# A change to a kernel

A Trainium2 kernel in Tile for eight cores. Each change is traced through the code before it is run; then its result is given, and at the end why.

## The inputs

From the reference program:

~~~python
D_MODEL = 1024
BATCH = 1
SEQ = 512
DEPTH = 1
CHUNK = 64
SSD_DIM = D_MODEL
SSD_HEAD_DIM = 64
SSD_HEADS = SSD_DIM // SSD_HEAD_DIM
SSD_NGROUPS = 2
SSD_STATE = 128
SSD_CONV = 4
POOL_DIM = D_MODEL
POOL_WINDOWS = (2, 4, 8, 16)
POOL_GROUPS = len(POOL_WINDOWS)
POOL_GROUP_DIM = POOL_DIM // POOL_GROUPS
MIX_DIM = SSD_DIM + POOL_DIM
CONV_DIM = SSD_DIM + 2 * SSD_NGROUPS * SSD_STATE
IN_DIM = SSD_DIM + CONV_DIM + SSD_HEADS + POOL_DIM
D_FF = 2816
NORM_EPS = 1e-6
kernel_name = "hybrid_ssd_pool_macaron_block"
_drawn_inputs = setup_float32
def setup_float32(seed: int = 0) -> dict:
    key = jax.random.key(0)
    ks = jax.random.split(key, 24)
    f32 = jnp.float32
    def nrm(k, shape, scale):
        return jax.random.normal(k, shape, f32) * scale
    def gain(k, shape):
        return 1.0 + 0.05 * jax.random.normal(k, shape, f32)
    L = DEPTH
    dt0 = jnp.exp(jax.random.uniform(ks[9], (L, SSD_HEADS), f32) * (math.log(0.1) - math.log(1e-3)) + math.log(1e-3))
    dt_bias = dt0 + jnp.log(-jnp.expm1(-dt0))
    return {
        "x": jax.random.normal(ks[0], (BATCH, SEQ, D_MODEL), f32),
        "ffn1_norm": gain(ks[1], (L, D_MODEL)),
        "ffn1_w_gate": nrm(ks[2], (L, D_MODEL, D_FF), D_MODEL ** -0.5),
        "ffn1_w_up": nrm(ks[3], (L, D_MODEL, D_FF), D_MODEL ** -0.5),
        "ffn1_w_down": nrm(ks[4], (L, D_FF, D_MODEL), D_FF ** -0.5),
        "mix_norm": gain(ks[5], (L, D_MODEL)),
        "w_in": nrm(ks[6], (L, D_MODEL, IN_DIM), D_MODEL ** -0.5),
        "conv_w": nrm(ks[7], (L, SSD_CONV, CONV_DIM), SSD_CONV ** -0.5),
        "conv_b": nrm(ks[8], (L, CONV_DIM), 0.02),
        "dt_bias": dt_bias,
        "a_log": jnp.log(jax.random.uniform(ks[10], (L, SSD_HEADS), f32, 1.0, 16.0)),
        "d_skip": gain(ks[11], (L, SSD_HEADS)),
        "ssd_norm": gain(ks[12], (L, SSD_DIM)),
        "pool_w": nrm(ks[13], (L, POOL_GROUPS, POOL_GROUP_DIM, POOL_GROUP_DIM), POOL_GROUP_DIM ** -0.5),
        "pool_scale": gain(ks[14], (L, POOL_DIM)),
        "w_out": nrm(ks[15], (L, MIX_DIM, D_MODEL), MIX_DIM ** -0.5),
        "ffn2_norm": gain(ks[16], (L, D_MODEL)),
        "ffn2_w_gate": nrm(ks[17], (L, D_MODEL, D_FF), D_MODEL ** -0.5),
        "ffn2_w_up": nrm(ks[18], (L, D_MODEL, D_FF), D_MODEL ** -0.5),
        "ffn2_w_down": nrm(ks[19], (L, D_FF, D_MODEL), D_FF ** -0.5),
        "final_norm": gain(ks[20], (D_MODEL,)),
    }
def setup_float32(seed=0):
    import zlib
    import numpy as np
    out = dict(_drawn_inputs(seed))
    spreads = {}
    factors = {'conv_b': 4.047, 'ffn2_norm': 3.817}
    for name, (base, spread) in spreads.items():
        noise = np.random.default_rng([zlib.crc32(name.encode()), seed]).standard_normal(out[name].shape)
        drawn = base * np.exp(spread * noise) if base else spread * noise
        out[name] = __import__('jax').numpy.asarray(drawn.astype(out[name].dtype))
    for name, factor in factors.items():
        out[name] = (out[name] * factor).astype(out[name].dtype)
    return out
def setup_inputs():
    return {k: jnp.asarray(v).astype(jnp.bfloat16) for k, v in setup_float32(0).items()}
~~~

## The kernel

This version passes the check below.

~~~python
import numpy as np
import ml_dtypes
import concourse.bass as bass
from concourse import mybir
AF = mybir.ActivationFunctionType
ALU = mybir.AluOpType
AX = mybir.AxisListType
BF = mybir.dt.bfloat16
F32 = mybir.dt.float32
GROUPS = [list(range(8))]
NH = 2
S = 512
D = 1024
TH = S // NH
T = TH // 8
Q = 128 // T
DW = D // Q
KQ = DW // 128
NT = TH // 128
NB = TH // 64
FF = 352
FT = [(0, 128), (128, 128), (256, 96)]
EPS = 1e-6
def input_shard_spec():
    ax = ("core_a", "core_b", "hbm")
    return {
        "ffn1_w_gate": (None, None, ax),
        "ffn1_w_up": (None, None, ax),
        "ffn1_w_down": (None, ax, None),
        "ffn2_w_gate": (None, None, ax),
        "ffn2_w_up": (None, None, ax),
        "ffn2_w_down": (None, ax, None),
        "dt_bias": (None, ax),
        "a_log": (None, ax),
        "d_skip": (None, ax),
    }
def _consts():
    p = np.arange(128)
    ident = (p[:, None] == p[None, :]).astype(np.float32)
    sel0 = 0.25 * ((p[:, None] % 16) == np.arange(16)[None, :])
    pair = (p[:, None] % T) == (p[None, :] % T)
    mask = np.where(p[None, :] >= p[:, None], 0.0, -1e30)
    tri = p[None, :] >= p[:, None]
    rest = np.concatenate([sel0, pair, mask, tri], axis=1)
    bands = np.zeros((4, 128, 272), np.float32)
    for g, w in enumerate((2, 4, 8, 16)):
        d = p[None, :] - p[:, None]
        inwin = (d >= 0) & (d < w)
        bands[g, :, 0:128] = inwin / np.minimum(p + 1, w)[None, :] - ident
        bands[g, :, 128:256] = inwin / w - ident
        tp = np.arange(16)
        dp = tp[None, :] + 128 - p[:, None]
        bands[g, :, 256:272] = (dp < w) / w
    b = ml_dtypes.bfloat16
    return ident.astype(b), rest.astype(b), bands.astype(b)
def kernel(tc, ins, outs):
    nc = tc.nc
    id_np, rest_np, bands_np = _consts()
    c_id = nc.inline_tensor(id_np, "c_id")
    c_rest = nc.inline_tensor(rest_np, "c_rest")
    c_bands = nc.inline_tensor(bands_np, "c_bands")
    out = outs[0]
    x = ins["x"][0]
    with (
        tc.sbuf_pool(name="w", bufs=1) as wp,
        tc.sbuf_pool(name="work", bufs=2) as kp,
        tc.psum_pool(name="mm", bufs=4) as pm,
        tc.psum_pool(name="sm", bufs=2) as psm,
        tc.psum_pool(name="pxp", bufs=1) as pxp,
        tc.psum_pool(name="pyp", bufs=1) as pyp_,
    ):
        def W(shape, dt, name, tag=None):
            return wp.tile(shape, dt, name=name, tag=tag or name)
        def K(shape, dt, tag, bufs=2):
            return kp.tile(shape, dt, name=tag, tag=tag, bufs=bufs)
        def PM():
            return pm.tile([128, 512], F32, name="mm", tag="mm")
        def PS():
            return psm.tile([128, 512], F32, name="sm", tag="sm")
        def PX():
            return pxp.tile([128, 512], F32, name="px", tag="px")
        DATA = mybir.DependencyInfo(mybir.DependencyClass.Sync, mybir.DependencyReason.DATA)
        pid = nc.sync.partition_id()
        grp = pid // 4
        pg = pid // 2
        dma = nc.sync.dma_start
        chain = []
        def cdma(depth=2, **kw):
            d = nc.sync.dma_start(**kw)
            if len(chain) >= depth:
                tc.add_manual_dep(d.ins, chain[-depth].name, DATA, reason="pace loads")
            chain.append(d.ins)
            return d
        def kview(ap):
            return ap.rearrange("(k p) c -> p k c", p=128)
        xt = [W([128, D], BF, f"xt{i}") for i in range(4)]
        wg1 = W([128, 8, FF], BF, "wg1")
        wu1 = W([128, 8, FF], BF, "wu1")
        wgv = kview(ins["ffn1_w_gate"][0])
        wuv = kview(ins["ffn1_w_up"][0])
        ident = W([128, 128], BF, "ident")
        prm0 = W([8, 128], BF, "prm0")
        prm = W([47, 128], BF, "prm")
        rest = W([128, 400], BF, "rest")
        nc.scalar.dma_start(out=ident[:], in_=c_id[:, :])
        nc.scalar.dma_start(out=prm0[:], in_=ins["ffn1_norm"][0].rearrange("(k p) -> k p", p=128))
        for i in range(2):
            dma(out=xt[i][:], in_=x[i * 128:(i + 1) * 128, :])
        for k in (0, 4):
            dma(out=wg1[:, k:k + 4], in_=wgv[:, k:k + 4])
        dma(out=wu1[:], in_=wuv[:])
        for i in range(2, 4):
            dma(out=xt[i][:], in_=x[i * 128:(i + 1) * 128, :])
        nc.scalar.dma_start(out=rest[:], in_=c_rest[:, :])
        wd1 = W([128, 3, D], BF, "wd1")
        dma(out=wd1[:, 0:2, :], in_=ins["ffn1_w_down"][0][0:256, :].rearrange("(j p) d -> p j d", p=128))
        dma(out=wd1[0:96, 2, :], in_=ins["ffn1_w_down"][0][256:352, :])
        for n, nm in enumerate(("mix_norm", "ffn2_norm", "ssd_norm", "pool_scale")):
            dma(out=prm[n * 8:(n + 1) * 8, :], in_=ins[nm][0].rearrange("(k p) -> k p", p=128))
        xres = [W([128, DW], BF, f"xres{h}") for h in range(NH)]
        for h in range(NH):
            for q in range(Q):
                dma(out=xres[h][q * T:(q + 1) * T, :],
                    in_=x[bass.ds(pid * T + h * TH, T), q * DW:(q + 1) * DW])
        wiv = kview(ins["w_in"][0])
        offs = {"B": 2048 + grp * 128, "C": 2304 + grp * 128, "x": 1024 + pid * 128,
                "z": pid * 128, "u": 2576 + pid * 128}
        win = {nm: W([128, 8, 130 if nm == "u" else 128], BF, f"win{nm}") for nm in offs}
        hv = W([128, 2, 2], BF, "hv")
        dsk = W([128, 1], BF, "dsk")
        for nm in ("u", "B", "C", "x", "z"):
            cdma(out=win[nm][:, :, 0:128], in_=wiv[:, :, bass.ds(offs[nm], 128)])
            if nm == "u":
                cdma(out=win["u"][:, :, 128:130], in_=wiv[:, :, bass.ds(2560 + pid * 2, 2)])
                for n, pn in enumerate(("dt_bias", "a_log")):
                    dma(out=hv[:, n, :], in_=ins[pn][0:1, :].to_broadcast([128, 2]))
                for hh in range(2):
                    dma(out=dsk[hh * 64:(hh + 1) * 64, :], in_=ins["d_skip"][0:1, hh:hh + 1].to_broadcast([64, 1]))
        coff = {"x": pid * 128, "B": 1024 + grp * 128, "C": 1280 + grp * 128}
        for n, nm in enumerate(("x", "B", "C")):
            dma(out=prm[32 + n * 4:36 + n * 4, :], in_=ins["conv_w"][0][:, bass.ds(coff[nm], 128)])
            dma(out=prm[44 + n:45 + n, :], in_=ins["conv_b"][0:1, bass.ds(coff[nm], 128)])
        band = W([128, 272], BF, "band")
        dma(out=band[:], in_=c_bands[bass.ds(pg, 1), :, :].rearrange("o p c -> p (o c)"))
        wpool = W([128, 8, 256], BF, "wpool")
        pwv = ins["pool_w"][0].rearrange("g (k p) d -> p (g k) d", p=128)
        for c in range(2):
            cdma(out=wpool[:, c * 4:(c + 1) * 4], in_=pwv[:, c * 4:(c + 1) * 4])
        wo = W([128, 16, D], BF, "wo")
        wov = kview(ins["w_out"][0])
        for c in (4, 5, 6, 7, 0, 1, 2, 3):
            cdma(out=wo[:, c * 2:(c + 1) * 2, :], in_=wov[:, c * 2:(c + 1) * 2, :])
        wg2 = W([128, 8, FF], BF, "wg2")
        wu2 = W([128, 8, FF], BF, "wu2")
        wgv2 = kview(ins["ffn2_w_gate"][0])
        wuv2 = kview(ins["ffn2_w_up"][0])
        for k in (0, 4):
            cdma(out=wg2[:, k:k + 4], in_=wgv2[:, k:k + 4])
            cdma(out=wu2[:, k:k + 4], in_=wuv2[:, k:k + 4])
        wd2 = W([128, 3, D], BF, "wd2")
        cdma(out=wd2[:, 0:2, :], in_=ins["ffn2_w_down"][0][0:256, :].rearrange("(j p) d -> p j d", p=128))
        cdma(out=wd2[0:96, 2, :], in_=ins["ffn2_w_down"][0][256:352, :])
        gf = W([128, DW], BF, "gf")
        for q in range(Q):
            cdma(out=gf[q * T:(q + 1) * T, :],
                 in_=ins["final_norm"][q * DW:(q + 1) * DW].unsqueeze(0).to_broadcast([T, DW]))
        ident32 = W([128, 128], BF, "ident32")
        nc.gpsimd.tensor_scalar(ident32[:], ident[:], 32.0, None, ALU.mult)
        identf = W([128, 128], F32, "identf")
        nc.gpsimd.tensor_copy(identf[:], ident[:])
        onesf = W([128, 128], F32, "onesf")
        nc.gpsimd.memset(onesf[:], 1.0)
        ones_bf = W([128, 128], BF, "ones_bf")
        nc.gpsimd.memset(ones_bf[:], 1.0)
        sel = W([128, NT, Q, 128], BF, "sel")
        nc.gpsimd.memset(sel[:], 0.0)
        pre = {}
        act = {}
        for nm in ("x", "B", "C"):
            pre[nm] = W([128, 3 + S], BF, f"pre{nm}")
            nc.gpsimd.memset(pre[nm][:, 0:3], 0.0)
            act[nm] = W([128, S], BF, f"act{nm}")
        for i in range(NT):
            for q in range(Q):
                nc.gpsimd.tensor_copy(sel[:, i, q, q * T + i * 16:q * T + i * 16 + 16], rest[:, 0:16])
        pair = W([128, 128], F32, "pair")
        nc.gpsimd.tensor_copy(pair[:], rest[:, 16:144])
        trif = W([128, 128], F32, "trif")
        nc.gpsimd.tensor_copy(trif[:], rest[:, 272:400])
        maskp = rest[:, 144:272]
        cv = W([128, 55], F32, "cv")
        def load_cols(src, n, c0):
            pt = PS()[:, 0:n]
            nc.tensor.matmul(pt, lhsT=src[:], rhs=ident[0:n, 0:n], start=True, stop=True)
            nc.vector.tensor_copy(cv[:, c0:c0 + n], pt)
        load_cols(prm0, 8, 0)
        g1, gm, g3, gs, gp = (cv[:, 8 * n:8 * n + 8] for n in range(5))
        cwc = lambda n, k: cv[:, 40 + n * 4 + k:41 + n * 4 + k]
        cbc = lambda n: cv[:, 52 + n:53 + n]
        I32 = mybir.dt.int32
        def rsqrt(src, shape, mul, add):
            v = nc.vector
            n = "_".join(map(str, shape[1:]))
            nx = K(shape, F32, f"rq_nx{n}")
            xx = K(shape, F32, f"rq_xx{n}")
            y = K(shape, F32, f"rq_y{n}")
            t = K(shape, F32, f"rq_t{n}")
            v.tensor_scalar(xx[:], src, mul, add, ALU.mult, ALU.add)
            v.tensor_scalar(t[:].bitcast(I32), xx[:].bitcast(I32), 1, None, ALU.logical_shift_right)
            v.tensor_scalar(nx[:], xx[:], -0.5, None, ALU.mult)
            v.tensor_scalar(y[:].bitcast(I32), t[:].bitcast(I32), -1, 0x5f3759df, ALU.mult, ALU.add)
            for _ in range(3):
                if shape[1:] == [1]:
                    v.scalar_tensor_tensor(t[:], y[:], nx[:], y[:], ALU.mult, ALU.mult)
                else:
                    v.tensor_tensor(t[:], y[:], y[:], ALU.mult)
                    v.tensor_tensor(t[:], t[:], nx[:], ALU.mult)
                v.scalar_tensor_tensor(y[:], t[:], 1.5, y[:], ALU.add, ALU.mult)
            return y
        xnT = [W([128, 8, TH], BF, f"xnT{h}") for h in range(NH)]
        def stage0(i):
            h, il = divmod(i, NT)
            junk = K([128, D], BF, "junk", 1)
            ss = K([128, 1], F32, "ss")
            nc.scalar.activation(junk[:], xt[i][:], AF.Square, accum_out=ss[:])
            r = rsqrt(ss[:], [128, 1], 1.0, D * EPS)
            dg = K([128, 128], BF, "dg")
            nc.vector.tensor_scalar(dg[:], ident32[:], r[:], None, ALU.mult)
            for hf in range(2):
                pt = PM().rearrange("p (k t) -> p k t", k=4)
                for k in range(4):
                    kt = hf * 4 + k
                    nc.tensor.matmul(pt[:, k, :], lhsT=xt[i][:, kt * 128:(kt + 1) * 128], rhs=dg[:],
                                     start=True, stop=True)
                nc.vector.tensor_tensor(
                    xnT[h][:, hf * 4:(hf + 1) * 4, il * 128:(il + 1) * 128], pt,
                    g1[:, hf * 4:(hf + 1) * 4].unsqueeze(2).to_broadcast([128, 4, 128]), ALU.mult)
        dest = {}
        for h in range(NH):
            for f in "ab":
                for i in range(NT):
                    dest[f"rb{f}{h}{i}"] = W([128, D], BF, f"rb{f}{h}{i}")
            for f in "mf":
                dest[f"ha{f}{h}"] = W([128, 8, 8 * T], BF, f"ha{f}{h}")
            dest[f"pr{h}"] = W([128, 8, T], BF, f"pr{h}")
            dest[f"yr{h}"] = W([128, 8, T], BF, f"yr{h}")
            dest[f"oa{h}"] = W([128, 8, DW], BF, f"oa{h}")
        turn = [0]
        def exchange(fn_kind, pairs, pat):
            sem = cc.sems[turn[0] % len(cc.sems)]
            turn[0] += 1
            inc = 0
            for dst, src in pairs:
                inc += cc.remote_dma_broadcast_einops(dst[:], src[:], remote_sem=sem, **{fn_kind: pat})
            cc.wait_inc(sem, inc, acquire=[dst[:] for dst, _ in pairs])
        def gate_up(rhs_of, wg, wu, korder=False):
            banks = []
            def mm(j, gu, k):
                f0, fs = FT[j]
                w = (wg, wu)[gu]
                nc.tensor.matmul(banks[j][0:fs, gu * TH:(gu + 1) * TH], lhsT=w[:, k, f0:f0 + fs], rhs=rhs_of(k),
                                 start=(k == 0), stop=(k == 7), skip_group_check=True)
            hid = []
            def evac(j):
                f0, fs = FT[j]
                pgt, put = banks[j][0:fs, 0:TH], banks[j][0:fs, TH:2 * TH]
                th = K([128, TH], BF, "th", 3)
                nc.scalar.activation(th[0:fs], pgt, AF.Tanh, scale=0.5)
                sg = K([128, TH], BF, "sg", 3)
                nc.vector.scalar_tensor_tensor(sg[0:fs], th[0:fs], 1.0, pgt, ALU.add, ALU.mult)
                hj = K([128, TH], BF, f"hid{j}")
                pm3 = lambda a: a.rearrange("f (s i a) -> f s i a", s=8, i=NT)
                nc.vector.tensor_tensor(hj[0:fs].rearrange("f (i s a) -> f s i a", s=8, i=NT),
                                        pm3(sg[0:fs]), pm3(put), ALU.mult)
                hid.append(hj)
            if korder:
                banks = [PM() for _ in range(3)]
                for gu in range(2):
                    for j in range(3):
                        for k in range(8):
                            mm(j, gu, k)
                        if gu:
                            evac(j)
            else:
                for j in range(3):
                    banks.append(PM())
                    for gu in range(2):
                        for k in range(8):
                            mm(j, gu, k)
                    evac(j)
            return hid
        def down(hid, wd, f, h):
            pairs = []
            for i in range(NT):
                pb = K([128, D], BF, "pb", 3)
                for n in range(2):
                    pd = PM()
                    for j, (f0, fs) in enumerate(FT):
                        nc.tensor.matmul(pd[:], lhsT=hid[j][0:fs, i * 128:(i + 1) * 128],
                                         rhs=wd[0:fs, j, n * 512:(n + 1) * 512], start=(j == 0), stop=(j == 2))
                    if n == 0:
                        nc.scalar.copy(pb[:, 0:512], pd[:])
                    else:
                        nc.vector.tensor_copy(pb[:, 512:1024], pd[:])
                pairs.append((dest[f"rb{f}{h}{i}"], pb))
            exchange("rearrange", pairs, "R (S a) f -> S (R a) f")
            return [d for d, _ in pairs]
        def reduce_x(rb, residuals):
            px = PX()[:, 0:DW]
            for n, rr in enumerate(residuals):
                nc.tensor.matmul(px, lhsT=ident[:], rhs=rr, start=(n == 0), stop=False, skip_group_check=True)
            for i in range(NT):
                for q in range(Q):
                    nc.tensor.matmul(px, lhsT=sel[:, i, q, :], rhs=rb[i][:, q * DW:(q + 1) * DW],
                                     start=False, stop=(i == NT - 1 and q == Q - 1), skip_group_check=True)
            return px
        def row_rstd(px):
            junk = K([128, DW], BF, "junk2", 1)
            ss = K([128, 1], F32, "ss2")
            nc.scalar.activation(junk[:], px, AF.Square, accum_out=ss[:])
            pt = PS()
            nc.tensor.matmul(pt[:, 0:1], lhsT=pair[:], rhs=ss[:], start=True, stop=True)
            return rsqrt(pt[:, 0:1], [128, 1], 1.0, D * EPS)
        def norm_gather(px, g, name):
            xb = W([128, DW], BF, f"xb{name}", f"xb{name[1]}")
            nc.vector.tensor_copy(xb[:], px)
            r = row_rstd(px)
            dg = K([128, 128], BF, "dg2")
            nc.vector.tensor_scalar(dg[:], ident32[:], r[:], None, ALU.mult)
            pt = PS()[:, 0:KQ * 128].rearrange("p (k q t) -> p k q t", k=KQ, q=Q)
            for k in range(KQ):
                nc.tensor.matmul(pt[:, k, :, :], lhsT=xb[:, k * 128:(k + 1) * 128], rhs=dg[:], start=True, stop=True)
            hs = K([128, 8 * T], BF, "hs")
            hsv = hs.rearrange("p (q k t) -> p k q t", q=Q, k=KQ)
            gv = g.rearrange("p (q k) -> p k q", q=Q)
            for k in range(KQ):
                nc.vector.tensor_tensor(hsv[:, k], pt[:, k], gv[:, k].unsqueeze(2).to_broadcast([128, Q, T]), ALU.mult)
            ha = dest[f"ha{name}"]
            exchange("repeat", [(ha, hs)], "R p f -> S p R f")
            lo = W([128, DW], BF, f"xlo{name}", f"xlo{name[1]}")
            nc.vector.tensor_tensor(lo[:], px, xb[:], ALU.subtract)
            return xb, lo, ha.rearrange("p r (k t) -> p r k t", k=8)
        Aneg = W([128, 2], F32, "Aneg")
        cdiag = W([128, 3, 4, 128], BF, "cdiag")
        cbh = W([128, 3], F32, "cbh")
        gsh = W([128, 8], F32, "gsh")
        dskf = W([128, 1], F32, "dskf")
        Ddiag = W([128, 128], BF, "Ddiag")
        def params():
            load_cols(prm, 47, 8)
            nc.scalar.activation(Aneg[:], hv[:, 1, :], AF.Exp)
            nc.vector.tensor_scalar(Aneg[:], Aneg[:], -1.0, None, ALU.mult)
            nc.vector.tensor_scalar(cbh[:], cv[:, 52:55], 0.5, None, ALU.mult)
            nc.vector.tensor_scalar(gsh[:], gs, 0.5, None, ALU.mult)
            nc.vector.tensor_copy(dskf[:], dsk[:])
            for n in range(3):
                for k in range(4):
                    nc.gpsimd.tensor_scalar(cdiag[:, n, k, :], ident[:], cwc(n, k), 0.5, ALU.mult, ALU.mult)
            nc.gpsimd.tensor_scalar(Ddiag[:], ident[:], dskf[:], None, ALU.mult)
        usb = [W([128, 128], BF, f"usb{i}") for i in range(4)]
        sz = [W([128, TH], BF, f"sz{h}") for h in range(NH)]
        dts = W([128, 4, 2], F32, "dts")
        dA = W([128, 4, 2], F32, "dA")
        ncs = W([128, 4, 2], F32, "ncs")
        Xd = W([128, 4, 128], BF, "Xd")
        def mixer_pool(h, ha):
            pu = PM()[:, 0:NT * 130].rearrange("p (i c) -> p i c", i=NT)
            rn = 128 // T
            for i in range(NT):
                for k in range(8):
                    for rr in range(rn):
                        nc.tensor.matmul(pu[rr * T:(rr + 1) * T, i, :], lhsT=ha[:, i * rn + rr, k, :],
                                         rhs=win["u"][:, k, :], start=(k == 0), stop=(k == 7), skip_group_check=True)
            g0 = h * NT
            v = K([128, NT, 2], F32, "v")
            nc.vector.tensor_tensor(v[:], pu[:, :, 128:130], hv[:, 0:1, :].to_broadcast([128, NT, 2]), ALU.add)
            nc.scalar.activation(dts[:, g0:g0 + NT, :], v[:], AF.Softplus)
            for i in range(NT):
                nc.vector.tensor_copy(usb[g0 + i][:], pu[:, i, 0:128])
            pp = PS()[:, 0:TH]
            for i in range(NT):
                gi = g0 + i
                bd = band[:, 0:128] if gi == 0 else band[:, 128:256]
                nc.tensor.matmul(pp[:, i * 128:(i + 1) * 128], lhsT=usb[gi][:], rhs=bd, start=True, stop=(gi == 0),
                                 skip_group_check=True)
                if gi > 0:
                    nc.tensor.matmul(pp[:, i * 128:i * 128 + 16], lhsT=usb[gi - 1][:], rhs=band[:, 256:272],
                                     start=False, stop=True, skip_group_check=True)
            po = K([128, 8, T], BF, "po")
            nc.vector.tensor_copy(po[:].rearrange("p r t -> p (r t)"), pp)
            pr = dest[f"pr{h}"]
            exchange("rearrange", [(pr, po)], "R p S f -> S p R f")
            nc.vector.tensor_tensor(dA[:, g0:g0 + NT, :], dts[:, g0:g0 + NT, :],
                                    Aneg[:].unsqueeze(1).to_broadcast([128, NT, 2]), ALU.mult)
            pc = PS()[:, 0:2 * NT].rearrange("p (i h) -> p i h", i=NT)
            for i in range(NT):
                for gj in range(g0 + i + 1):
                    nc.tensor.matmul(pc[:, i, :], lhsT=(trif if gj == g0 + i else onesf)[:], rhs=dA[:, gj, :],
                                     start=(gj == 0), stop=(gj == g0 + i), skip_group_check=True)
            csd = K([128, 2, NT, 128], F32, "csd", 1)
            csc = K([128, NT, 2], F32, "csc")
            nc.vector.tensor_copy(csc[:], pc)
            nc.vector.tensor_scalar(ncs[:, g0:g0 + NT, :], csc[:], -1.0, None, ALU.mult)
            nc.vector.tensor_tensor(csd[:], identf[:].unsqueeze(1).unsqueeze(1).to_broadcast([128, 2, NT, 128]),
                                    csc[:].rearrange("p i h -> p h i").unsqueeze(3).to_broadcast([128, 2, NT, 128]),
                                    ALU.mult)
            prow = PM().rearrange("p (h t) -> p h t", h=2)
            nc.tensor.matmul(prow, lhsT=onesf[:], rhs=csd[:].rearrange("p h i t -> p h (i t)"), start=True, stop=True)
            row = K([128, 2, TH], F32, "row")
            nc.scalar.copy(row[:], prow)
            cm = K([128, 2, NT, 128], F32, "cm")
            nc.vector.tensor_tensor(cm[:], row[:].rearrange("p h (i t) -> p h i t", i=NT),
                                    maskp.unsqueeze(1).unsqueeze(1).to_broadcast([128, 2, NT, 128]), ALU.add)
            return pr, row, cm
        def mixer_proj(h, ha):
            t0 = h * TH
            def proj(nm):
                p_ = PM()[:, 0:TH]
                pv = p_.rearrange("p (r t) -> p r t", r=8)
                for k in range(8):
                    nc.tensor.matmul(pv, lhsT=win[nm][:, k, :], rhs=ha[:, :, k, :], start=(k == 0), stop=(k == 7))
                return p_
            def conv(n, nm):
                pc = PM()[:, 0:TH]
                for k in range(4):
                    nc.tensor.matmul(pc, lhsT=cdiag[:, n, k, :], rhs=pre[nm][:, t0 + k:t0 + k + TH],
                                     start=(k == 0), stop=(k == 3))
                th = K([128, TH], BF, "thc", 3)
                nc.scalar.activation(th[:], pc, AF.Tanh, bias=cbh[:, n:n + 1])
                nc.vector.tensor_scalar(th[:], th[:], 1.0, None, ALU.add)
                nc.vector.scalar_tensor_tensor(act[nm][:, t0:t0 + TH], pc, cbh[:, n:n + 1], th[:], ALU.add, ALU.mult)
            order = ((1, "B"), (2, "C"), (0, "x"))
            for n, nm in order:
                p_ = proj(nm)
                nc.scalar.copy(pre[nm][:, 3 + t0:3 + t0 + TH], p_)
            pz = proj("z")
            tz = K([128, TH], BF, "tz")
            nc.scalar.activation(tz[:], pz, AF.Tanh, scale=0.5)
            nc.vector.scalar_tensor_tensor(sz[h][:], tz[:], 1.0, pz, ALU.add, ALU.mult)
            for n, nm in order:
                conv(n, nm)
        def mixer_attn(h, row, cm):
            t0 = h * TH
            g0 = h * NT
            ptx = PS()[:, 0:NT * 128].rearrange("p (i c) -> p i c", i=NT)
            for i in range(NT):
                nc.tensor.matmul(ptx[:, i, :], lhsT=act["x"][:, t0 + i * 128:t0 + (i + 1) * 128], rhs=ident[:],
                                 start=True, stop=True, skip_group_check=True)
            nc.vector.tensor_tensor(
                Xd[:, g0:g0 + NT, :].rearrange("p i (h c) -> p i h c", h=2),
                ptx.rearrange("p i (h c) -> p i h c", h=2),
                dts[:, g0:g0 + NT, :].unsqueeze(3).to_broadcast([128, NT, 2, 64]), ALU.mult)
            py = pyp_.tile([128, 512], F32, name="py", tag="py")[:, 0:TH]
            nc.tensor.matmul(py, lhsT=Ddiag[:], rhs=act["x"][:, t0:t0 + TH], start=True, stop=False,
                             skip_group_check=True)
            for j in range(g0 + NT):
                c0 = max(0, j - g0) * 128
                w = TH - c0
                pg_ = PM()[:, 0:w]
                nc.tensor.matmul(pg_, lhsT=act["B"][:, j * 128:(j + 1) * 128], rhs=act["C"][:, t0 + c0:t0 + TH],
                                 start=True, stop=True)
                E = K([128, 2, TH], BF, "E", 3)
                M = K([128, 2, TH], BF, "M", 3)
                for hh in range(2):
                    b_ = ncs[:, j, hh:hh + 1]
                    if j < g0:
                        nc.scalar.activation(E[:, hh, 0:w], row[:, hh, :], AF.Exp, bias=b_)
                    else:
                        jj = j - g0
                        nc.scalar.activation(E[:, hh, 0:128], cm[:, hh, jj, :], AF.Exp, bias=b_)
                        if w > 128:
                            nc.scalar.activation(E[:, hh, 128:w], row[:, hh, c0 + 128:TH], AF.Exp, bias=b_)
                nc.vector.tensor_tensor(M[:, :, 0:w], E[:, :, 0:w], pg_.unsqueeze(1).to_broadcast([128, 2, w]),
                                        ALU.mult)
                for hh in range(2):
                    nc.tensor.matmul(py[hh * 64:(hh + 1) * 64, c0:TH], lhsT=Xd[:, j, hh * 64:(hh + 1) * 64],
                                     rhs=M[:, hh, 0:w], start=False, stop=(j == g0 + NT - 1), skip_group_check=True)
            yg = K([128, 8, T], BF, "yg")
            nc.vector.tensor_tensor(yg[:].rearrange("p r t -> p (r t)"), py, sz[h][:], ALU.mult)
            yr = dest[f"yr{h}"]
            exchange("rearrange", [(yr, yg)], "R p S f -> S p R f")
            return yr
        def recv_pool(h, pr, xb, lo):
            pyp = PS()[:, 0:8 * T].rearrange("p (k t) -> p k t", k=8)
            for g in range(4):
                for dd in range(2):
                    for c in range(2):
                        nc.tensor.matmul(pyp[:, g * 2 + dd, :], lhsT=wpool[:, g * 2 + c, dd * 128:(dd + 1) * 128],
                                         rhs=pr[:, g * 2 + c, :], start=(c == 0), stop=(c == 1), skip_group_check=True)
            ypT = K([128, 8, T], BF, "ypT")
            nc.vector.tensor_tensor(ypT[:], pyp, gp.unsqueeze(2).to_broadcast([128, 8, T]), ALU.mult)
            px = PX()[:, 0:DW]
            nc.tensor.matmul(px, lhsT=ident[:], rhs=xb[:], start=True, stop=False, skip_group_check=True)
            nc.tensor.matmul(px, lhsT=ident[:], rhs=lo[:], start=False, stop=False, skip_group_check=True)
            for k in range(8):
                for q in range(Q):
                    nc.tensor.matmul(px[q * T:(q + 1) * T, :], lhsT=ypT[:, k, :],
                                     rhs=wo[:, 8 + k, q * DW:(q + 1) * DW], start=False, stop=False,
                                     skip_group_check=True)
            return px
        def recv_ssd(h, px, yr):
            sq = K([128, 8, T], BF, "sq")
            nc.scalar.activation(sq[:], yr[:], AF.Square)
            ps_ = PS()[:, 0:2 * T].rearrange("p (g t) -> p g t", g=2)
            for g in range(2):
                for r in range(4):
                    nc.tensor.matmul(ps_[:, g, :], lhsT=ones_bf[:], rhs=sq[:, g * 4 + r, :], start=(r == 0),
                                     stop=(r == 3), skip_group_check=True)
            ygg = K([128, 8, T], BF, "ygg")
            nc.vector.tensor_tensor(ygg[:], yr[:], gsh[:].unsqueeze(2).to_broadcast([128, 8, T]), ALU.mult)
            rr = rsqrt(ps_, [128, 2, T], 0.25 / 512, EPS)
            yn = K([128, 8, T], BF, "yn")
            for g in range(2):
                nc.vector.tensor_tensor(yn[:, g * 4:(g + 1) * 4, :], ygg[:, g * 4:(g + 1) * 4, :],
                                        rr[:, g, :].unsqueeze(1).to_broadcast([128, 4, T]), ALU.mult)
            for k in range(8):
                for q in range(Q):
                    nc.tensor.matmul(px[q * T:(q + 1) * T, :], lhsT=yn[:, k, :],
                                     rhs=wo[:, k, q * DW:(q + 1) * DW], start=False, stop=(k == 7),
                                     skip_group_check=True)
            return px
        def finish(h, s):
            px = reduce_x(s["rb"], [s["xb"][:], s["lo"][:]])
            r = row_rstd(px)
            ob = K([128, DW], BF, "ob")
            r32 = K([128, 1], F32, "r32")
            nc.vector.tensor_scalar(r32[:], r[:], 32.0, None, ALU.mult)
            nc.vector.scalar_tensor_tensor(ob[:], px, r32[:], gf[:], ALU.mult, ALU.mult)
            oa = dest[f"oa{h}"]
            exchange("repeat", [(oa, ob)], "R p f -> S p R f")
            ov = out[0].rearrange("(h r t) (q f) -> h q t r f", h=NH, r=8, q=Q)
            for q in range(Q):
                dma(out=ov[h, q], in_=oa[q * T:(q + 1) * T])
        A, B = dict(), dict()
        def ffn1_reduce(h, s):
            px = reduce_x(s["rb"], [xres[h][:]])
            s["xb"], s["lo"], s["ha"] = norm_gather(px, gm, f"m{h}")
        def ffn2_gather(h, s):
            px = recv_ssd(h, s["px"], s["yr"])
            s["xb"], s["lo"], s["ha"] = norm_gather(px, g3, f"f{h}")
        with tc.collective(replica_groups=GROUPS, shared_outs=[t[:] for t in dest.values()], sems=8) as cc:
            stage0(0)
            stage0(1)
            A["hid"] = gate_up(lambda k: xnT[0][:, k, :], wg1, wu1, korder=True)
            stage0(2)
            stage0(3)
            A["rb"] = down(A["hid"], wd1, "a", 0)
            B["hid"] = gate_up(lambda k: xnT[1][:, k, :], wg1, wu1)
            params()
            ffn1_reduce(0, A)
            B["rb"] = down(B["hid"], wd1, "a", 1)
            A["pr"], A["row"], A["cm"] = mixer_pool(0, A["ha"])
            mixer_proj(0, A["ha"])
            ffn1_reduce(1, B)
            A["yr"] = mixer_attn(0, A["row"], A["cm"])
            A["px"] = recv_pool(0, A["pr"], A["xb"], A["lo"])
            B["pr"], B["row"], B["cm"] = mixer_pool(1, B["ha"])
            ffn2_gather(0, A)
            mixer_proj(1, B["ha"])
            B["yr"] = mixer_attn(1, B["row"], B["cm"])
            B["px"] = recv_pool(1, B["pr"], B["xb"], B["lo"])
            A["hid"] = gate_up(lambda k: A["ha"][:, :, k, :], wg2, wu2)
            ffn2_gather(1, B)
            A["rb"] = down(A["hid"], wd2, "b", 0)
            B["hid"] = gate_up(lambda k: B["ha"][:, :, k, :], wg2, wu2)
            finish(0, A)
            B["rb"] = down(B["hid"], wd2, "b", 1)
            finish(1, B)
~~~

## The check

Each version is built for the chip and then run in the instruction-level simulator with its race detector on. The run must end, and the outputs must be finite and agree with the reference within bounds. A version can fail by a data race, a semaphore race, a deadlock, NaN or inf, wrong values, a read of memory that it has not written, or a refusal by the build. The simulator fills memory that was never written with NaN and refuses most reads of bytes that still belong to an earlier tile. Tile gives a tile its slot at its first write; tiles of one tag take their slots in the order in which the code first writes them, while other ready work may be reordered; a deadlock over slots is found when the kernel is built.

## Change 1, to the kernel above

~~~diff
--- before.py
+++ after.py
@@ -65,8 +65,8 @@
         tc.sbuf_pool(name="w", bufs=1) as wp,
         tc.sbuf_pool(name="work", bufs=2) as kp,
         tc.psum_pool(name="mm", bufs=4) as pm,
-        tc.psum_pool(name="sm", bufs=2) as psm,
-        tc.psum_pool(name="pxp", bufs=1) as pxp,
+        tc.psum_pool(name="sm", bufs=1) as psm,
+        tc.psum_pool(name="pxp", bufs=2) as pxp,
         tc.psum_pool(name="pyp", bufs=1) as pyp_,
     ):
         def W(shape, dt, name, tag=None):
@@ -539,6 +539,7 @@
             px = recv_ssd(h, s["px"], s["yr"])
             s["xb"], s["lo"], s["ha"] = norm_gather(px, g3, f"f{h}")
         with tc.collective(replica_groups=GROUPS, shared_outs=[t[:] for t in dest.values()], sems=8) as cc:
+            hi = tc.high_priority
             stage0(0)
             stage0(1)
             A["hid"] = gate_up(lambda k: xnT[0][:, k, :], wg1, wu1, korder=True)
@@ -547,22 +548,28 @@
             A["rb"] = down(A["hid"], wd1, "a", 0)
             B["hid"] = gate_up(lambda k: xnT[1][:, k, :], wg1, wu1)
             params()
-            ffn1_reduce(0, A)
+            with hi():
+                ffn1_reduce(0, A)
             B["rb"] = down(B["hid"], wd1, "a", 1)
             A["pr"], A["row"], A["cm"] = mixer_pool(0, A["ha"])
             mixer_proj(0, A["ha"])
-            ffn1_reduce(1, B)
+            with hi():
+                ffn1_reduce(1, B)
             A["yr"] = mixer_attn(0, A["row"], A["cm"])
             A["px"] = recv_pool(0, A["pr"], A["xb"], A["lo"])
             B["pr"], B["row"], B["cm"] = mixer_pool(1, B["ha"])
-            ffn2_gather(0, A)
+            with hi():
+                ffn2_gather(0, A)
             mixer_proj(1, B["ha"])
             B["yr"] = mixer_attn(1, B["row"], B["cm"])
             B["px"] = recv_pool(1, B["pr"], B["xb"], B["lo"])
             A["hid"] = gate_up(lambda k: A["ha"][:, :, k, :], wg2, wu2)
-            ffn2_gather(1, B)
+            with hi():
+                ffn2_gather(1, B)
             A["rb"] = down(A["hid"], wd2, "b", 0)
             B["hid"] = gate_up(lambda k: B["ha"][:, :, k, :], wg2, wu2)
-            finish(0, A)
+            with hi():
+                finish(0, A)
             B["rb"] = down(B["hid"], wd2, "b", 1)
-            finish(1, B)
+            with hi():
+                finish(1, B)
~~~

### Trace

1. The diff, hunk by hunk.
   - `tc.psum_pool(name="sm", bufs=1)`: tag `sm`, all `PS()` tiles, goes from two banks to one.
   - `tc.psum_pool(name="pxp", bufs=2)`: tag `px`, all `PX()` tiles, goes from one bank to two.
   - `hi = tc.high_priority`: a new name, with no memory.
   - `with hi():` wraps `ffn1_reduce(0)`, `ffn1_reduce(1)`, `ffn2_gather(0)`, `ffn2_gather(1)`, `finish(0)`, `finish(1)`. It alters the scheduling priority of their instructions. Operands, shapes and the order of calls are unchanged, so `turn` advances as before.

2. PSUM space. A `[128, 512]` F32 tile is 2048 bytes per partition, one bank. The pools are mm 4, sm 1, px 2 and py 1, which makes 8 banks. The Trainium skill's PSUM page gives 8 banks per partition, so the sum fits exactly.

3. Does any `PS()` tile have to stay live while the next is first written? Taken in code order:
   - `load_cols(prm0)`: matmul into `pt`, then `tensor_copy(cv…, pt)` ends it. The second call, in `params()`, does the same.
   - `row_rstd`: one matmul into `pt[:, 0:1]`. In `rsqrt` only the first line, `v.tensor_scalar(xx[:], src, …)`, reads it; the lines after it use `xx`, `nx`, `y`, `t` in SBUF.
   - `norm_gather`: a second `pt` is written with `rhs=dg`. `dg` needs `r`, so the previous bank has already been read. Its readers are the KQ = 256/128 = 2 multiplies into `hsv`.
   - `mixer_pool`: `pp` ends at the copy into `po`. `pc` ends at `tensor_copy(csc[:], pc)`; `ncs` and `csd` read `csc`.
   - `mixer_attn`: `ptx` ends at the multiply into `Xd`.
   - `recv_pool`: `pyp` ends at the multiply into `ypT`.
   - `recv_ssd`: `ps_` ends at the first line of `rsqrt`.
   No function holds two. Each last read stands before the next first write in program order, so one slot suffices.

4. Can priority turn the single slot into a cycle? Say `ffn1_reduce(1)` becomes ready early. Its `pt` may not be first written before the `pp` and `pc` of `mixer_pool(0)`, since tiles of one tag start in code order. Those need only A's gathered `ham0` and parameters. Conversely `ptx` of `mixer_attn(0)` must follow the two `sm` tiles of `ffn1_reduce(1)`. Those need B's `rb`, produced by `down(B["hid"], wd1, "a", 1)`, which stands earlier and uses nothing from `mixer_attn(0)`. In general, where each last read stands before the first write that needs its slot, as here, the earliest unscheduled instruction has all its inputs and its slot predecessors' reads earlier in the code, so something can always proceed. The result is lost overlap, not a cycle.

5. `px` in order: reduce0 slot 0, reduce1 slot 1, recv_pool0 slot 0, recv_pool1 slot 1, finish0 slot 0, finish1 slot 1. Recv_pool0 reuses slot 0 after reduce0's last reader, `lo = px - xb`. `lo` is itself an operand of `recv_pool(0)`, so data forces its second matmul into `px` to come after that reader as well. Recv_pool1 follows reduce1 the same way. Finish0 reads `s["lo"]` of `f0`, written from recv_pool0's `px`; finish1 likewise.

6. Do the two open `px` groups disturb each other's `has_written` bits? `start=(n == 0)` clears one bank, by the skill's PSUM page. The slots are separate banks. Inside each bank the first `ident` matmul covers all 128 partitions, and the later row groups of 32 accumulate onto set bits.

7. Did the single `px` bank order semaphore reuse? The turns are 0 down a0, 1 m0, 2 down a1, 3 pr0, 4 m1, 5 yr0, 6 pr1, 7 f0, 8 yr1, 9 f1, 10 down b0, 11 oa0, 12 down b1, 13 oa1. With eight semaphores, 2 and 10 share one, on different chains. Formerly recv_pool0's `px` had to wait for reduce1's `px`, hence for wait 2. That tie is gone. Can a peer's turn 10 now arrive before a core's wait 2?

8. Turn 10 follows f0 (turn 7) from every core, and each turn 7 needs yr0 (turn 5) from every core. Turn 5 follows `ptx`. In tag `sm`, `ptx` comes after reduce1's `row_rstd` tile, whose matmul needs `ss` from the `px` that consumed `rb` after wait 2. With one `sm` slot it must even be released first. So every core passes wait 2 before its turn 5. Closed.

9. The other pairs.
   - 0/8: turn 8 needs m1 (turn 4), behind reduce0's `sm` tile, which consumed turn 0.
   - 1/9: turn 9 needs yr1, behind `mixer_pool(0)`'s `pp`, which consumed m0.
   - 3/11: one chain; f0 contains recv_pool0's use of `pr`.
   - 4/12: one chain, B.
   - 5/13: turn 13 needs turn 12 from all, and that needs f1. F1's `ps_` follows recv_ssd0's `ps_`, which consumed yr0.
   All are ordered through data or `sm` order.

10. SBUF slots under reordering. `xb0` and `xlo0` have one slot each: m0 is read in `recv_pool(0)`, and f0 is written from the resulting `px`. `junk2` (one buffer) and `ss2`, `dg2`, `hs` (two) carry tracked dependencies and start in code order. No destination in `dest` is shared by two exchanges.

11. `tc.high_priority` itself and the placement of `wait_inc` are not defined in the printed lines, so no fault is drawn from them. Bodies inside `hi()` still carry their recorded dependencies.

12. Forecast: the riskiest change is the semaphore pair 2/10, loosened by the second `px` bank. It is closed by `ptx = PS()` following the `PS()` of `row_rstd` in `ffn1_reduce(1)`. Banks sum to eight and every `sm` tile is consumed before the next, so the version should pass.

Verdict before the run: it passes the check (chance of passing: 85 in 100).

### Result

The version passed the check.

## Why change 1 passed

A near version read memory that it had not written, or went out of bounds:

~~~text
concourse.bass_interp.WorkerFailure: Worker process crashed during simulation: 1 (exit code 1), 2 (exit code 1), 3 (exit code 1), 4 (exit code 1), 5 (exit code 1), 6 (exit code 1), 7 (exit code 1), 8 (exit code 1)
Worker 1 raised RuntimeError: Attempt to read data for sbuf tensor cv_233 (id: 46) accessed memory that's uninitialized
(The other workers' errors are in this exception's `raised`, and on stderr.)
~~~

From that version to this one:

~~~diff
--- before.py
+++ after.py
@@ -548,7 +548,7 @@
             A["rb"] = down(A["hid"], wd1, "a", 0)
             B["hid"] = gate_up(lambda k: xnT[1][:, k, :], wg1, wu1)
+            params()
             with hi():
                 ffn1_reduce(0, A)
-            params()
             B["rb"] = down(B["hid"], wd1, "a", 1)
             A["pr"], A["row"], A["cm"] = mixer_pool(0, A["ha"])
~~~

The easiest place to break was the order of `params()` and `ffn1_reduce(0, A)`. `cv` is filled in two parts: `load_cols(prm0, 8, 0)` writes columns 0 to 7, and `load_cols(prm, 47, 8)`, inside `params()`, writes columns 8 to 54. `ffn1_reduce` passes `gm`, which is `cv[:, 8:16]`, to `norm_gather`, where `gv[:, k]` is multiplied into `hsv`. So the writer of those bytes must be traced before that read.

This version keeps `params()` directly before `with hi(): ffn1_reduce(0, A)`, so Tile records the read after the write, and the raised priority keeps that dependency. The near version calls `params()` after the block. The multiply is then traced with no earlier writer of columns 8 to 15, so nothing makes it wait. The message, "sbuf tensor cv_233 … accessed memory that's uninitialized", names `cv`; it does not name the reading instruction, but the `gm` multiply is the only read of columns 8 to 54 that the near version traces before `params()`. The rule comes from the code and the message: a read waits only for writes that the code issued before it.

The PSUM change also holds: 4 + 1 + 2 + 1 = 8 banks, the limit on the skill's PSUM page, and each `sm` tile has its last read in the code before the next one's first write.

On a chip. No chip run of this version is shown, and a pass in the simulator leaves that open.

The trace in hindsight. The forecast was right. Steps 2 to 5 decided the PSUM part: eight banks, one `sm` tile live at a time, and `px` slots alternating 0, 1, 0, 1, 0, 1, all confirmed on recount.

The trace did not reach the near version's fault. Step 11 says "Bodies inside `hi()` still carry their recorded dependencies" but never checks that the writer of `gm` is traced first. Step 3 names the second `load_cols` call in `params()` without tying its columns 8 to 54 to the read in `ffn1_reduce(0)`.

Step 11 left `tc.high_priority` and the placement of `wait_inc` open; the pass shows that neither brings a fault in this schedule in the simulator. Here `cc.wait_inc` only declares that the semaphore will gain a count; the later reads and writes of the buffers in `acquire=` on that core wait for it, so "wait 2" in steps 7 and 8 is the wait of the matmuls that read `rb`. The semaphore pairs in steps 7 to 9 hold on recount.

To carry over. When calls are wrapped in a priority block or moved around one, check for each tile they read, column range by column range, that the call which writes it still stands earlier in the code; and when PSUM buffers move between pools, recount the banks and the tiles of the reduced tag that are live together.
